# A change to a kernel

A Trainium2 kernel in raw Bass. Each change is traced through the code before it is run; then its result is given, and at the end why.

## The inputs

From the reference program:

~~~python
D_MODEL = 1024
BATCH = 1
SEQ = 512
DEPTH = 2
N_MIXERS = 2
HEAD_DIM = 128
N_MAIN_HEADS = 12
N_MEM_HEADS = 4
N_MEM = 256
INNER = (N_MAIN_HEADS + N_MEM_HEADS) * HEAD_DIM
MAIN_W = N_MAIN_HEADS * HEAD_DIM
MEM_W = N_MEM_HEADS * HEAD_DIM
RET_KEY_DIM = HEAD_DIM // 2
BLOCK_Q = 128
RET_CHUNK = 128
ROPE_BASE = 10000.0
EPS = 1e-6
NEG = -1e30
FOX_IN = 3 * MAIN_W + N_MAIN_HEADS + MEM_W + INNER
RET_IN = 2 * N_MAIN_HEADS * RET_KEY_DIM + MAIN_W + MEM_W + INNER
N_FOX = len(range(0, DEPTH, N_MIXERS))
N_RET = len(range(1, DEPTH, N_MIXERS))
DEPTH_2 = 1
GRID_W = 64
CTX_LEN = 256
D_HYENA = 512
D_GLA = D_MODEL - D_HYENA
GLA_HEADS = 4
GLA_DK = D_GLA // 2
GLA_DV = D_GLA
GLA_HEAD_DK = GLA_DK // GLA_HEADS
GLA_HEAD_DV = GLA_DV // GLA_HEADS
GATE_RANK = 16
GATE_NORMALIZER = 16.0
GLA_CHUNK = 64
SHORT_CONV = 3
FILTER_EMB = 33
FILTER_BANDS = (FILTER_EMB - 1) // 2
FILTER_HIDDEN = 64
FAST_DECAY_PCT = 0.3
SLOW_DECAY_PCT = 1.5
DECAY_TARGET = 1e-2
D_FF = 4 * D_MODEL
def setup_inputs(seed=0):
    out = dict(first_inputs(seed))
    for name, value in second_inputs(seed + 1).items():
        if name != "x":
            out[name + "_2"] = value
    return out
def setup_inputs(seed=0):
    import zlib
    import numpy as np
    out = dict(_drawn_inputs(seed))
    spreads = {}
    factors = {'mem_norm_g': 8.0,
     'ctx_2': 3.322,
     'c_ctx_2': 4.573,
     'conv_b_2': 4.389,
     'gk_w_fwd_2': 3.048,
     'gk_b_fwd_2': 8.0,
     'gk_w_bwd_2': 4.036,
     'gk_b_bwd_2': 8.0,
     'gla_norm_2': 8.0,
     'norm_mlp_2': 3.795}
    for name, (base, spread) in spreads.items():
        noise = np.random.default_rng([zlib.crc32(name.encode()), seed]).standard_normal(out[name].shape)
        drawn = base * np.exp(spread * noise) if base else spread * noise
        out[name] = __import__('jax').numpy.asarray(drawn.astype(out[name].dtype))
    for name, factor in factors.items():
        out[name] = (out[name] * factor).astype(out[name].dtype)
    return out
~~~

## The kernel

This version passes the check below. Parts that the changes do not touch are left out, as marked.

~~~python
import math
from contextlib import ExitStack
import numpy as np
import concourse.bass as bass
from concourse import mybir
ALU = mybir.AluOpType
ACT = mybir.ActivationFunctionType
AX = mybir.AxisListType
F32 = mybir.dt.float32
F32R = mybir.dt.float32r
BF16 = mybir.dt.bfloat16
U32 = mybir.dt.uint32
# ... lines 13 to 15 left out
T = 512
MAGIC = 12582912.0
# ... lines 18 to 31 left out
class Line:
# ... lines 33 to 42 left out
    def do(self, f, *a, after=(), **k):
        self.wait(*after)
        self.count.n += 1
        self.work.append((f, a, k, self.count.sem, 1))
        return (self.count, self.count.n)
    def dma(self, f, dst, src, count, after=()):
        self.wait(*after)
        count.n += 16
        self.work.append((f, (dst, src), {}, count.sem, 16))
        return (count, count.n)
# ... lines 53 to 60 left out
class Tiles(list):
    def __init__(self):
        super().__init__()
        self.high = []
class Bank:
    def __init__(self, ap):
        self.ap, self.free = ap, ()
# ... lines 68 to 135 left out
def build(nc, a, out, stack):
    V, S, G, PE, SP = nc.vector, nc.scalar, nc.gpsimd, nc.tensor, nc.sync
# ... lines 138 to 142 left out
    def at(name, shape, kb, dt=F32, extra=0):
        return nc.alloc_sbuf_tensor_at(name, shape, dt, offset=BASE + int(kb * KB) + extra)
    pe, dve, act, pool, sp = (Line(count("s_" + n)) for n in ("pe", "dve", "act", "pool", "sp"))
# ... lines 146 to 148 left out
    s_sw = [count("s_sw%d" % i) for i in range(2)]
    s_d = [count("s_d%d" % i) for i in range(2)]
    s_c = [count("s_c%d" % i) for i in range(10)]
    s_out = count("s_out")
    psum = stack.enter_context(nc.psum_tensor("banks", [128, 8, 512], F32))
# ... lines 154 to 156 left out
    X = at("X", [128, 8, T], 44)
    HH = at("HH", [128, 8, T], 60, F32R)
    HL = at("HL", [128, 8, T], 76, F32R)
# ... lines 160 to 175 left out
    eps, mod, modc = small["eps"], small["mod"], small["modc"]
    def P(name, i=0, n=1):
        o = PAR[name][0] + i
        return par[:, o:o + n]
    def copy(dst, src, after=()):
        return act.do(S.activation, dst, src, ACT.Copy, after=after)
    def copy_scaled(dst, src, scale, after=()):
        return act.do(S.activation, dst, src, ACT.Copy, scale=scale, after=after)
    def afn(dst, src, f, after=(), **k):
        return act.do(S.activation, dst, src, f, after=after, **k)
    def tt(dst, x, y, op, after=()):
        return dve.do(V.tensor_tensor, dst, x, y, op, after=after)
    def ts(dst, x, s1, s2, op0, op1=None, after=()):
        if op1 is None:
            return dve.do(V.tensor_scalar, dst, x, s1, None, op0, after=after)
        return dve.do(V.tensor_scalar, dst, x, s1, s2, op0, op1, after=after)
    def stt(dst, x, s, y, op0, op1, after=()):
        return dve.do(V.scalar_tensor_tensor, out=dst, in0=x, scalar=s, in1=y, op0=op0, op1=op1, after=after)
    def vcopy(dst, src, after=()):
        return dve.do(V.tensor_copy, dst, src, after=after)
    def mm(dst, w, x, start, stop, after=(), mark=False):
        f = pe.do if mark else pe.quiet
        return f(PE.matmul, dst, w, x, start=start, stop=stop, skip_group_check=True, after=after)
    def tr(dst, x, after=(), mark=False):
        f = pe.do if mark else pe.quiet
        return f(PE.transpose, dst, x, ident[:, :], after=after)
    bank = [Bank(psum[:, i, :]) for i in range(8)]
    lot = [0]
    def halves(t, h_dst, l_dst, after, bias=None):
        return low_half(t, h_dst, l_dst, high_half(t, h_dst, after, bias), after, bias)
    def high_half(t, h_dst, after, bias=None):
        if bias is None:
            return copy(h_dst, t, after=after)
        return afn(h_dst, t, ACT.Identity, bias=bias, after=after)
    def low_half(t, h_dst, l_dst, m, after, bias=None):
# ... lines 211 to 215 left out
        return tt(l_dst, t, h_dst.bitcast(F32), ALU.subtract, after=[m, *after])
# ... lines 217 to 247 left out
    def ada(g, k, s, m):
# ... lines 249 to 251 left out
        for w, c in targets:
            acc = ada_acc[w][:, :]
            if k == 0:
                m2 = ts(acc, raw[:, s, :], c[:, 0:1], None, ALU.mult, after=[m, *silu_c, *ada_free[w]])
            else:
                m2 = stt(acc, raw[:, s, :], c[:, k:k + 1], acc, ALU.mult, ALU.add, after=[m, ada_mark[w]])
            ada_mark[w] = m2
        raw_free[s] = [m2]
        if k == 7:
            at_u = st["take"] + 4
            later.append((at_u, ada_reduce(targets[0][0], mod[:, 8 * g:8 * g + 8], P("bada", 8 * g, 8))))
            if g < 2:
                later.append((at_u + 1, ada_reduce(targets[1][0], modc[:, 8 * g:8 * g + 8], P("bada", 8 * g, 8))))
    def split_next():
# ... lines 266 to 277 left out
        q = u % NW
        m1 = copy(wh[:, q, :], raw[:, s, :], after=[m, *w_free[q]])
        if u < 9:
            m2 = tt(wl[:, q, :], raw[:, s, :], wh[:, q, :].bitcast(F32), ALU.subtract, after=[m1, *w_free[q]])
        else:
            m2 = pool.do(G.tensor_tensor, wl[:, q, :], raw[:, s, :], wh[:, q, :].bitcast(F32), ALU.subtract, after=[m1])
        raw_free[s] = [m2]
        ready[u] = m1, m2
        load_raw()
        return True
    def take():
        u = st["take"]
        st["take"] += 1
        while st["nsplit"] <= u + 2 and split_next():
            pass
        while later and later[0][0] <= u:
            later.pop(0)[1]()
# ... lines 295 to 305 stand in the diff
                kk = kts[k]
                s0 = first and k == 0
                af = [mh, *([after.high[kk]] if halved else after)] + (list(b.free) if s0 else [])
                mm(b.ap[:, 0:n], wa, xh[:, kk, 0:n], s0, False, after=af)
                mm(b.ap[:, 0:n], wa, xl[:, kk, 0:n], False, False, after=[after[kk]] if halved else ())
            for k in range(4):
                wb = w[1][:, k, 128 * nt:128 * nt + 128]
                e = mm(b.ap[:, 0:n], wb, xh[:, kts[k], 0:n], False, last and k == 3, mark=(k == 3), after=[ml])
            banks[nt].done = e
        if slot is None:
            release(q, e)
    def tokens(xh, xl, nt_tok, kh, after, banks, slot=None):
        q, m = slot or take()
        w = [wh[:, q, :].rearrange("p (k n) -> p k n", k=4), wl[:, q, :].rearrange("p (k n) -> p k n", k=4)]
        for t in range(nt_tok):
            b = banks[t // 2]
            o = b.ap[:, 256 * (t % 2):256 * (t % 2) + 256]
            for k in range(4):
                kk = 4 * kh + k
                s0 = kh == 0 and k == 0
                af = [*m, *([after[kk]] if isinstance(after, Tiles) else after)] + (list(b.free) if s0 else [])
                ha, la = xh[:, kk, 128 * t:128 * t + 128], xl[:, kk, 128 * t:128 * t + 128]
                mm(o, ha, w[0][:, k, :], s0 and t % 2 == 0, False, after=af)
                mm(o, la, w[0][:, k, :], False, False)
# ... lines 330 to 339 stand in the diff
            q, m, e = tokens(xh, xl, n, kh, after, banks)
            release(q, e)
    def take_128():
        q, m = take()
        w = [wh[:, q, :].rearrange("p (k n) -> p k n", k=8), wl[:, q, :].rearrange("p (k n) -> p k n", k=8)]
        return q, m, w
    def slot_128(q, m, w, xh, xl, n, after, b):
        for k in range(8):
            hi, lo = ([after.high[k]], [after[k]]) if after else ((), ())
            mm(b.ap[:, 0:n], w[0][:, k, :], xh[:, k, 0:n], k == 0, False, after=[m[0], *hi, *b.free])
            mm(b.ap[:, 0:n], w[0][:, k, :], xl[:, k, 0:n], False, False, after=lo)
            e = mm(b.ap[:, 0:n], w[1][:, k, :], xh[:, k, 0:n], False, k == 7, mark=(k == 7), after=[m[1]])
        b.done = e
        return e
    C0 = 167.5
    T1, T2 = at("T1", [128, T], C0 + 30), at("T2", [128, T], C0 + 32)
    R = at("R", [128, T], C0 + 38)
    ACC = at("ACC", [128, T], C0 + 24)
    ACC2 = at("ACC2", [128, T], C0 + 22)
    one = eps[:, 1:2]
    M = {}
# ... lines 361 to 366 left out
    def add_square(t, n, first, after, acc=None, scale=1.0, name="acc"):
        acc = acc or ACC
        i, q, tf = temp()
        m = afn(q[:, 0:n], t, ACT.Square, after=[*after, *tf], scale=scale)
        if first:
            m = vcopy(acc[:, 0:n], q[:, 0:n], after=[m, *M.get(name + " free", [])])
        else:
            m = tt(acc[:, 0:n], acc[:, 0:n], q[:, 0:n], ALU.add, after=[m, M[name]])
        tfree[i] = [m]
        M[name] = m
    def last_square(t, after):
        i, q, tf = temp()
        M["last"] = i, q, afn(q[:, :], t, ACT.Square, after=[*after, *tf])
    def rstd(src, after, n, dim, dst, dst_free, b):
        last = M.pop("last", None)
        e = mm(b.ap[:, 0:n], ones[:, :], src, True, last is None, after=[*after, *b.free, M["cst"]], mark=True)
        if last:
            i, q, m = last
            e = mm(b.ap[:, 0:n], ones[:, :], q[:, 0:n], False, True, after=[m], mark=True)
            tfree[i] = [e]
        m = afn(dst, b.ap[:, 0:n], ACT.Ln, after=[e, M["eps"], *dst_free], scale=1.0 / dim, bias=eps[:, 0:1])
        b.free = [m]
        return e, afn(dst, dst, ACT.Exp, after=[m], scale=-0.5)
    def acc_rstd(n, free=(), b=bank[6]):
        e, m = rstd(ACC[:, 0:n], [M["acc"]], n, 1024, R[:, 0:n], [*M.get("R free", []), *free], b)
        M["acc free"] = [e]
        return m
    def normed(src, g, rm, n, xh, xl, after, bias=None, ks=range(8), before=None, scale=None):
        scale = scale or R
        ms, low = Tiles(), []
        def finish_low():
            i, *a = low.pop()
            if k < 2:
                lot[0] = 2
            ms.append(low_half(*a))
            tfree[i] = [ms[-1]]
        for k in ks:
            mb = [before(k)] if before else []
            i, t, tf = temp()
            m = stt(t[:, 0:n], src[:, k, 0:n], g(k), scale[:, 0:n], ALU.mult, ALU.mult, after=[rm, *tf, *after, *mb])
            b = None if bias is None else bias(k)
            mh = high_half(t[:, 0:n], xh[:, k, 0:n], [m, *after], b)
            ms.high.append(mh)
            if low:
                finish_low()
            low.append((i, t[:, 0:n], xh[:, k, 0:n], xl[:, k, 0:n], mh, [m, *after], b))
        if low:
            finish_low()
            M["R free"] = [m]
        return ms
    MX = at("MX", [128, 8, 256], 148)
    MH, ML = at("MH", [128, 8, 256], 124, F32R), at("ML", [128, 8, 256], 132, F32R)
    maskf = at("maskf", [128, 128], 183.5)
    RM = at("RM", [128, 1, 256], C0 + 8)
    m_par = sp.dma(SP.dma_start, par[:, :], a["par"], s_par)
    load_raw()
    m_xs = [sp.dma(SP.dma_start, X[:, 2 * i:2 * i + 2, :], a["xT"][:, 2 * i:2 * i + 2, :], s_x[i]) for i in range(4)]
    for _ in range(2):
        load_raw()
    m_cst = sp.dma(SP.dma_start, ident[:, :], a["cst"][:, 0:128], s_c[0])
    m_cst = sp.dma(SP.dma_start, ones[:, :], a["cst"][:, 128:256], s_c[0])
    m_cst = sp.dma(SP.dma_start, maskf[:, :], a["cst"][:, 256:384], s_c[0])
    M["cst"], M["par"] = m_cst, m_par
    m_mem = [sp.dma(SP.dma_start, MX[:, 4 * i:4 * i + 4, :], a["memT"][:, 4 * i:4 * i + 4, :], s_mem[i])
             for i in range(2)]
    for _ in range(NRAW - 3):
# ... lines 433 to 440 stand in the diff
    split_next()
    for k in range(8):
        scaled_halves(X, "g0", k, HH, HL, x_h, m_xs[k // 2])
    split_next()
    q, m, w = take_128()
    for k in range(8):
        add_square(X[:, k, :], T, k == 0, [m_xs[k // 2]])
    for k in range(8):
        scaled_halves(MX, "gm", k, MH, ML, mem_h, m_mem[k // 4])
    f_done = slot_128(q, m, w, HH, HL, T, x_h, bank[4])
    release(q, f_done)
    unit_f(HH, HL)
# ... lines 453 to 466 stand in the diff
    M["kv", 0], M["kv", 1] = [], []
    def mem_keys(l, j, b, beside=None):
        for kh in range(2):
            q, (mh, ml) = take()
            w = [v[:, q, :].rearrange("p (k n) -> p k n", k=4) for v in (wh, wl)]
            for nt in range(2):
                o = b.ap[:, 256 * nt:256 * nt + 256]
                for k in range(4):
                    kk = 4 * kh + k
                    s0 = kh == 0 and k == 0
                    wa = w[0][:, k, 128 * nt:128 * nt + 128]
                    mm(o, wa, MH[:, kk, :], s0 and nt == 0, False, after=[mh, mem_h.high[kk], *(b.free if s0 else ())])
                    mm(o, wa, ML[:, kk, :], False, False, after=[mem_h[kk]])
                for k in range(4):
                    e = mm(o, w[1][:, k, 128 * nt:128 * nt + 128], MH[:, 4 * kh + k, :], False, kh == 1 and k == 3,
                           after=[ml], mark=(k == 3))
            release(q, e)
            if kh == 0 and beside:
                beside()
        def keep():
            m = tt(km[l][:, 2 * j:2 * j + 2, :], b.ap.rearrange("p (n t) -> p n t", n=2), RM[:, 0:1, :].to_broadcast([128, 2, 256]),
                   ALU.mult, after=[e, M["rm"]])
            b.free = [m]
            M["kv", l].append(m)
        return keep
    def mem_values(l, j, b):
        unit_t(MH, ML, 2, mem_h, [b])
        for t in range(2):
            m = copy_scaled(vm[l][:, t, 256 * j:256 * j + 256], b.ap[:, 256 * t:256 * t + 256], rcol[:, t:t + 1],
                            [b.done, M["rm col"]])
        b.free = [m]
        M["kv", l].append(m)
    OFF = {0: 0, 1: T, 3: 896, 2: 1024}
    BK = {0: 2, 1: 3, 3: 3, 2: 4}
    Kt, Qt = at("Kt", [128, 2, T], C0), at("Qt", [128, 2, T], C0 + 4)
    Vt, Zt = at("Vt", [128, 4, 256], C0 + 8), at("Zt", [128, 2, T], C0 + 12)
    Sc, PT = at("Sc", [128, 1280], C0 + 16), at("PT", [128, 1280], C0 + 21)
    CB, CT = at("CB", [128, T], C0 + 26), at("CT", [128, T], C0 + 28)
    QSCALE = 1.0 / math.sqrt(128.0)
    mx, nmx, sm, rs = small["mx"], small["nmx"], small["sum"], small["rs"]
    def region(j):
        o = 0 if j != 3 else 384
        return bank[BK[j]], bank[BK[j]].ap[:, o:o + T - 128 * j]
    def gate_in(j, after, dst, r=None):
        i, t, tf = temp()
        if r is not None:
            m = tt(dst, bank[j].ap, r[0], ALU.mult, after=[bank[j].done, r[1], *after])
            bank[j].free = [m]
            m2 = afn(t[:, :], dst, ACT.Tanh, after=[m, *tf], scale=0.5)
            m = stt(dst, t[:, :], 1.0, dst, ALU.add, ALU.mult, after=[m2])
            tfree[i] = [m]
            return m
        m = afn(t[:, :], bank[j].ap, ACT.Tanh, after=[bank[j].done, *tf], scale=0.5)
        m = stt(dst, t[:, :], 1.0, bank[j].ap, ALU.add, ALU.mult, after=[m, *after])
        tfree[i] = [m]
        bank[j].free = [m]
        return m
    def store_v(after, r=None):
        es = []
        if r is not None:
            for t in range(4):
                es.append(copy_scaled(Vt[:, t, :], bank[t // 2].ap[:, 256 * (t % 2):256 * (t % 2) + 256], r[0][:, t:t + 1],
                                      [bank[t // 2].done, r[1], *after]))
                bank[t // 2].free = [es[-1]]
            M["v"] = es[-1:]
            return
        for t in range(2):
            dst, src = Vt[:, 2 * t:2 * t + 2, :], bank[t].ap.rearrange("p (t n) -> p t n", t=2)
            f = copy if t == 0 else vcopy
            es.append(f(dst, src, after=[bank[t].done, *after]))
            bank[t].free = [es[-1]]
        M["v"] = es
# ... lines 539 to 546 left out
    def finish(tile, gate, gm, e, b):
        i, t, tf = temp()
        m = stt(t[:, :], b.ap, 0.5, gate, ALU.mult, ALU.mult, after=[e, *gm, *tf])
        b.free = [m]
# ... lines 551 to 554 left out
    def mem_scores(l, h):
        S4 = Sm.rearrange("p (i m) -> p i m", i=4)
        for i in range(4):
            b = bank[2 + i // 2]
            e = mm(b.ap[:, 256 * (i % 2):256 * (i % 2) + 256], Qt[:, h % 2, 128 * i:128 * i + 128], km[l][:, h, :],
                   i % 2 == 0, i % 2 == 1, after=[M["q", h % 2], *M["kv", l], *b.free], mark=True)
            if i % 2:
                m = dve.do(V.tensor_reduce, mx[:, i - 1:i + 1], b.ap.rearrange("p (i m) -> p i m", i=2), AX.X, ALU.max,
                           after=[e, *M.get("mx free", [])])
        M["q read"] = e
        m = ts(nmx[:, 0:4], mx[:, 0:4], -1.0, None, ALU.mult, after=[m, *M.get("nmx free", [])])
        for i in range(4):
            b = bank[2 + i // 2]
            x = afn(S4[:, i, :], b.ap[:, 256 * (i % 2):256 * (i % 2) + 256], ACT.Exp, bias=nmx[:, i:i + 1],
                    accum_out=sm[:, i:i + 1], after=[m, *M.get("s read", []), *M.get("sm free", [])])
            if i % 2:
                b.free = [x]
        M["nmx free"] = [x]
        m = dve.do(V.reciprocal, rs[:, 0:4], sm[:, 0:4], after=[x])
        M["sm free"] = [m]
        for i in range(4):
            m2 = ts(S4[:, i, :], S4[:, i, :], rs[:, i:i + 1], None, ALU.mult, after=[m])
        M["s"] = m2
    def mem_turn(h):
        S4 = Sm.rearrange("p (i m) -> p i m", i=4)
        for j in range(2):
            b = bank[(4, 7)[j]]
            for i in range(4):
                e = tr(b.ap[:, 128 * i:128 * i + 128], S4[:, i, 128 * j:128 * j + 128],
                       after=[M["s"], *b.free], mark=(i == 3))
            M["pt", j] = (copy, vcopy)[j](PT[:, T * j:T * j + T], b.ap, after=[e, *M.get("pt readers", [])])
            b.free = [M["pt", j]]
        M["s read"] = [e]
    def mem_attend(l, h):
        b = bank[5]
        for j in range(2):
            e = mm(b.ap, vm[l][:, j, 128 * h:128 * h + 128], PT[:, T * j:T * j + T], j == 0, j == 1,
                   after=[M["pt", j], *M["kv", l], *b.free], mark=(j == 1))
        M["pt readers"] = [e]
        finish(12 + h, Zt[:, h % 2, :], [M["z", h % 2]], e, b)
    def project_out(l, steps):
        for n in range(4):
            for q, k in enumerate((12, 0, 4, 8)):
                deps = [M["oh", kk] for kk in range(k, k + 4)]
                features(OH, OL, range(k, k + 4), T, q == 0, q == 3, deps, bank[0:2])
                for f in steps.get((n, q), ()):
                    f()
            for j in range(2):
                t = 2 * n + j
# ... lines 604 to 613 stand in the diff
        b = bank[j]
        if r is not None:
            M["q", j] = stt(Qt[:, j, :], b.ap, scale, r[0], ALU.mult, ALU.mult, after=[b.done, r[1], *after])
            b.free = [M["q", j]]
# ... lines 618 to 646 stand in the diff
    keep0 = mem_keys(0, 0, bank[2], x_scale)
    RX, RXC = (R[:, :], M["rx"]), (rcol[:, 2:6], M["rx col"])
    for j in range(2):
        store_q(j, QSCALE, [], RX)
    keep1 = mem_keys(0, 1, bank[3])
    M["rm"], M["rm col"] = scales(ACC2, "accm", 256, RM[:, 0, :], 0, bank[6], bank[7])
    m = tt(CT[:, :], bank[4].ap, R[:, :], ALU.mult, after=[f_done, M["rx"]])
    bank[4].free = [m]
    m = afn(CB[:, :], CT[:, :], ACT.Abs, after=[m], bias=P("bf"))
    m2 = ts(CT[:, :], CT[:, :], P("bf"), 0.0, ALU.add, ALU.min, after=[m])
    m = afn(CB[:, :], CB[:, :], ACT.Exp, after=[m], scale=-1.0)
    keep0()
    keep1()
    for n, d in (("c", small["sc"]), ("cc", small["scc"])):
        m1 = afn(d[:, :], P(n, 0, 8), ACT.Tanh, after=[m_par], scale=0.5)
        m1 = ts(d[:, :], d[:, :], 1.0, 0.5, ALU.add, ALU.mult, after=[m1])
        silu_c.append(tt(d[:, :], d[:, :], P(n, 0, 8), ALU.mult, after=[m1, m_par]))
    vcopy(identb[:, :], ident[:, :], after=[m_cst])
    M["bf"] = vcopy(maskb[:, :], maskf[:, :])
    unit_f(HH, HL)
    m = afn(CB[:, :], CB[:, :], ACT.Ln, after=[m], bias=one)
    for j in range(2):
        M["z", j] = gate_in(j, [], Zt[:, j, :], RX)
    mem_scores(0, 0)
    m = tt(CB[:, :], CT[:, :], CB[:, :], ALU.subtract, after=[m, m2])
    m = dve.do(V.tensor_tensor_scan, CT[:, :], ones[:, 0:1].to_broadcast([128, T]), CB[:, :], 0.0, ALU.mult, ALU.add,
               after=[m])
    M["ct"] = m
    M["cb readers"] = [m]
    mem_values(0, 0, bank[5])
    mem_values(0, 1, bank[6])
    mem_turn(0)
    mem_scores(0, 1)
# ... lines 680 to 702 left out
    bank[6].free = [M["cq"]]
# ... lines 704 to 711 left out
    def fox_scores(h):
        j = h % 2
        cb = M["cb"]
        done = {}
# ... lines 716 to 722 left out
        done[2] = done[0]
        free = {2: [], 3: [], 4: []}
# ... lines 725 to 740 left out
        for i in (3, 2, 0, 1):
            s = Sc[:, OFF_S[i]:OFF_S[i] + 128 * (i + 1)]
            m2 = ts(s, s, rs[:, i:i + 1], None, ALU.mult, after=[m])
# ... lines 744 to 747 left out
    def fox_turn(h):
        for j in (0, 1, 3, 2):
# ... lines 750 to 755 left out
            bb, n, o0, js = (bank[2], T, 0, [0]) if j == 0 else (bank[3], T, T, [1, 3]) if j == 3 else (bank[4], 256, 1024, [2])
            m = (copy, vcopy)[j == 3](PT[:, o0:o0 + n], bb.ap[:, 0:n], after=[e, *M["pt readers"]])
            for x in js:
                M["pt", x] = m
            bb.free = [m]
        M["s read"] = [e]
    def main_attend(h, b):
        attend(h, lambda j: Vt[:, j, 128 * (h % 2):128 * (h % 2) + 128], b)
        M["pt readers"] = [M["pt read"]]
    def fox_attend(h):
        main_attend(h, bank[5])
        finish(h, Zt[:, h % 2, :], [M["z", h % 2]], M["o", h], bank[5])
    for p in range(6):
        unit_f(HH, HL)
        for j in range(2):
            M["k", j] = tt(Kt[:, j, :], bank[j].ap, R[:, :], ALU.mult, after=[bank[j].done, *([M["k read"]] if p else [])])
            bank[j].free = [M["k", j]]
        if p:
            fox_turn(2 * p - 1)
        else:
            mem_turn(3)
        unit_f(HH, HL)
        for j in range(2):
            store_q(j, QSCALE, [M["q read"]], RX)
        if p:
            fox_attend(2 * p - 1)
        else:
            mem_attend(0, 3)
        fox_scores(2 * p)
        unit_t(HH, HL)
        store_v([M["v read"]] if p else M["kv", 1], RXC)
        fox_turn(2 * p)
        unit_f(HH, HL)
        for j in range(2):
# ... lines 790 to 803 stand in the diff
    SQ = at("SQ", [128, T], C0 + 28)
    COS, SIN = at("COS", [128, T], 144), at("SIN", [128, T], 146)
    m_cos = sp.dma(SP.dma_start, COS[:, :], a["rot"][:, 0:T], s_c[1], after=[M["pe"]])
    m_cos = sp.dma(SP.dma_start, SIN[:, :], a["rot"][:, T:2 * T], s_c[1])
    d_free = [[M["pe"], M["x", 7]], [M["pe"], M["x", 7]]]
    M["d"] = {}
# ... lines 810 to 826 stand in the diff
        for b in range(4):
# ... lines 828 to 837 stand in the diff
        m1 = tt(t[:, :], KX[:, :], COS[:, :], ALU.mult, after=[mk, *tf])
        m2 = tt(KS_[:, :], KS_[:, :], SIN[:, :], ALU.mult, after=[sk])
# ... lines 840 to 907 stand in the diff
        e = mm(bank[2].ap, FW[:, l, :], fs["src"][:, :], True, True, after=[fs["m"], *bank[2].free], mark=True)
        m = ts(FH[:, :], bank[2].ap, P("fb", l), P("fr"), ALU.add, ALU.mult, after=[e, *loads])
        bank[2].free = [m]
        m2 = ts(FA[:, :], FH[:, :], 0.5 / math.pi, MAGIC, ALU.mult, ALU.add, after=[m])
        m2 = ts(FA[:, :], FA[:, :], MAGIC, None, ALU.subtract, after=[m2])
        m = stt(FH[:, :], FA[:, :], -TWO_PI_HI, FH[:, :], ALU.mult, ALU.add, after=[m2])
        m = stt(FH[:, :], FA[:, :], -TWO_PI_LO, FH[:, :], ALU.mult, ALU.add, after=[m])
        m = ts(FH[:, :], FH[:, :], PI_BELOW, -PI_BELOW, ALU.min, ALU.max, after=[m])
        fs["m"] = afn(FH[:, :], FH[:, :], ACT.Sin, after=[m])
# ... lines 917 to 924 stand in the diff
        fs["w"] = [m1]
        if t == 0:
            m1 = dve.do(V.memset, A1[0:1, :], 0.0, after=[m1])
        tt(UR[:, t, :], FA[:, :], A1[:, :], ALU.add, after=[m1, m0, M["v read"], M["z read"]])
        m = tt(US[:, t, :], FA[:, :], A1[:, :], ALU.subtract)
        for d, y in enumerate((FA, A1)):
            i, q, tf = temp()
            m = afn(q[:, :], y[:, :], ACT.Square, after=[m1, m0, *tf])
            if t == 0 and d == 0:
                m = vcopy(EN[:, :], q[:, :], after=[m])
            else:
                m = tt(EN[:, :], EN[:, :], q[:, :], ALU.add, after=[m, M["en"]])
            M["en"] = m
            tfree[i] = [m]
        fs["hp"].append(m)
    chs = small["tq"][:, 0:4]
    def filter_norm():
        for c in range(4):
            e = mm(bank[4].ap[:, c:c + 1], EN[:, 128 * c:128 * c + 128], ones[:, 0:1], c == 0, c == 3,
                   after=[M["en"], *bank[4].free], mark=(c == 3))
        m = afn(chs, bank[4].ap[:, 0:4], ACT.Ln, after=[e], bias=eps[:, 0:1])
        bank[4].free = [m]
# ... lines 947 to 953 stand in the diff
        steps[at_step] = [lambda i=i: filter_taps(i)]
    project_out(1, steps)
    m_hp, en_read = fs["hp"], fs["en"]
    PEL = bank[1].done
    FT, IT = at("FT", [128, 4, 2, 256], 124), at("IT", [128, 2, 2, T], 132)
    KS = at("KS", [128, 8, T], 140)
    UT = at("UT", [128, 4, T], 156)
    UK = at("UK", [128, 4, T], C0 + 16)
    X1 = at("X1", [128, 2, T], C0 + 26)
    m_ft = sp.dma(SP.dma_start, FT[:, :, :, :], a["dft"], s_c[4], after=[PEL])
    m_it = sp.dma(SP.dma_start, IT[:, :, :, :], a["idft"], s_c[8])
    gx, gxc, gx2, gfx = small["gx"], small["gxc"], small["gx2"], small["gfx"]
    m_gx = stt(gx[:, :], mod[:, 8:16], 1.0, P("gmix", 0, 8), ALU.add, ALU.mult, after=ada_done)
    stt(gx2[:, :], mod[:, 32:40], 1.0, P("gmlp", 0, 8), ALU.add, ALU.mult)
    tt(gfx[:, :], gx[:, :], P("gf", 0, 8), ALU.mult, after=[m_gx])
    M["gx"] = stt(gxc[:, :], modc[:, 8:16], 1.0, P("gmix", 0, 8), ALU.add, ALU.mult)
    e2 = mm(bank[7].ap, ones[:, :], ACC2[:, :], True, True, after=[M["acc2"], *bank[7].free], mark=True)
    rm = acc_rstd(T)
    i, t, tf = temp()
    m = tt(t[:, :], R[:, :], R[:, :], ALU.mult, after=[rm, *tf])
    m = tt(t[:, :], bank[7].ap, t[:, :], ALU.mult, after=[m, e2])
    bank[7].free, tfree[i] = [m], [m]
    R2 = at("R2", [128, T], C0 + 20)
    m = afn(R2[:, :], t[:, :], ACT.Ln, after=[m], scale=1.0 / 1024, bias=eps[:, 0:1])
    tfree[i] = [m]
    m = afn(R2[:, :], R2[:, :], ACT.Exp, after=[m], scale=-0.5)
    rm2 = tt(R2[:, :], R2[:, :], R[:, :], ALU.mult, after=[m])
    x_done = M["x", 7]
    def phases(x_cos, x_sin, ft, after, banks):
        es = []
        for n, (x, cs, k0) in enumerate(((x_cos, 0, 0), (x_cos, 0, 2), (x_sin, 1, 0), (x_sin, 1, 2))):
            b = banks[n]
            for k in (k0, k0 + 1):
                e = mm(b.ap, FT[:, k, cs, 128 * ft:128 * ft + 128], x[:, k, :], k == k0, k == k0 + 1,
# ... lines 988 to 990 left out
    banks = [bank[2:6], [bank[6], bank[7], bank[0], bank[1]]]
# ... lines 992 to 997 left out
    def beside(k):
        if k == 4:
            keep_spectrum(0)
        return rm2
# ... lines 1002 to 1008 left out
    bank[4].free = [M["k", 0, 2]]
# ... lines 1010 to 1018 left out
        bank[j].free = [m]
# ... lines 1020 to 1028 left out
        b.free = [M["uk", c]]
    x0, turns, x1_read = [], [], []
    for half in range(2):
# ... lines 1032 to 1039 left out
        for j in range(2):
            c = 2 * half + j
            i, t, tf = temp()
# ... lines 1043 to 1055 left out
    def times(b, k, after, dst=None):
# ... lines 1057 to 1062 left out
    def product(ft, banks, es):
# ... lines 1064 to 1066 left out
        for n, op, parts in ((2, ALU.add, ((ec, kez), (ez, kec), (oc, koz), (oz, koc))),
# ... lines 1068 to 1072 left out
            n1, t1, m1 = times(parts[1][0][0], parts[1][1], [parts[1][0][1]])
# ... lines 1074 to 1079 left out
            n2, t2, m2 = times(parts[2][0][0], parts[2][1], [parts[2][0][1]])
# ... lines 1081 to 1095 left out
    banks = [[bank[6], bank[7], bank[2], bank[3]], [bank[4], bank[5], bank[6], bank[7]]]
# ... lines 1097 to 1103 left out
    unit_f(HH, HL, banks=og_banks)
# ... lines 1105 to 1108 left out
    for c in range(4):
        b = bank[4 + c]
        for odd in range(2):
            for cs in range(2):
                for ft in range(2):
                    last = odd == 1 and cs == 1 and ft == 1
# ... lines 1115 to 1118 left out
    def hyena_out(c):
        b = bank[4 + c]
        i, t, tf = temp()
        m = afn(t[:, :].rearrange("p (n two) -> p two n", two=2), b.ap.rearrange("p (two n) -> p two n", two=2),
                ACT.Copy, after=[inverse[c], M["chs"], *tf], scale=chs[:, c:c + 1])
        b.free = [m]
# ... lines 1125 to 1133 left out
    GR, GW = at("GR", [128, T], 160), at("GW", [128, 2, 256], 162)
# ... lines 1135 to 1142 left out
    rm = acc_rstd(256, b=bank[4])
# ... lines 1144 to 1150 left out
        bank[j].free = [m]
# ... lines 1152 to 1164 left out
    bank[4].free = [m]
    g1 = dve.do(V.memset, GR[32:33, :], 1.0, after=[m])
    m = copy(GC[:, :], bank[5].ap[:, 0:256], after=[e])
    bank[5].free = [m]
    g2 = dve.do(V.memset, GC[32:33, :], 1.0, after=[m])
    def log_gates(b, src, t0, d, dst, ready):
# ... lines 1171 to 1173 left out
        i, t, tf = temp()
# ... lines 1175 to 1179 left out
        b.free = [m]
# ... lines 1181 to 1197 left out
        bank[j].free = [M["kT", j]]
    M["kc"] = copy(KC[:, :, :], bank[4].ap.rearrange("p (t n) -> p t n", t=2), after=[bank[4].done, *wide])
    bank[4].free = [M["kc"]]
# ... lines 1201 to 1210 left out
        bank[4].free = [M["vc", half]]
# ... lines 1212 to 1264 left out
        b.free = [m]
# ... lines 1266 to 1275 left out
    def gla_ends(i, d):
# ... lines 1277 to 1282 left out
        m2 = afn(x[:, :], b.ap, ACT.Exp, after=[e, *xf], scale=0.0625)
        b.free = [m2]
# ... lines 1285 to 1292 left out
        for n, (t, mk, s) in enumerate(seq):
# ... lines 1294 to 1298 left out
        b.free = [m]
# ... lines 1300 to 1307 left out
        b.free = [M["ss", d]]
# ... lines 1309 to 1313 left out
        last = 64 * c + (63 if d == 0 else 0)
        M["ss", d] = stt(SS[d][:, n + 1, :], SS[d][:, n, :], EP[d][:, last:last + 1], b.ap[:, 0:256],
                         ALU.mult, ALU.add, after=[e, M["ss", d], M["ep", d]])
        b.free = [M["ss", d]]
# ... lines 1318 to 1343 left out
        it, t, tf = temp()
# ... lines 1345 to 1355 left out
        it, t, tf = temp()
        m = stt(t[:, :], b.ap, 0.5, R[:, :], ALU.mult, ALU.mult, after=[m, *tf])
        b.free = [m]
# ... lines 1359 to 1394 left out
        for kh in range(2):
# ... lines 1396 to 1407 left out
    rm = acc_rstd(T)
# ... lines 1409 to 1444 left out
    rm = acc_rstd(T)
# ... lines 1446 to 1448 left out
    sp.wait(stored)
# ... lines 1450 to 1475 left out
    cos, sin = np.cos(ang), np.sin(ang)
# ... lines 1477 to 1497 left out
    fz = np.concatenate([z, np.tile(delta[None], (128, 1))], 1)
# ... lines 1499 to 1549 left out
    fo = np.zeros((128, 1024), f32)
# ... lines 1551 to 1570 left out
~~~

## The check

Each version is built for the chip and then run in the instruction-level simulator with its race detector on. The run must end, and the outputs must be finite and agree with the reference within bounds. A version can fail by a data race, a semaphore race, a deadlock, NaN or inf, wrong values, a read of memory that it has not written, or a refusal by the build. The simulator fills memory that was never written with NaN and refuses most reads of bytes that still belong to an earlier tile. The race detector takes semaphore waits and drains, with what follows from them, as order. Queue order serves between TensorE's matmuls and transposes, except in the row-tile case below; on another engine it does not order a compute instruction's write after an earlier compute instruction's read, whatever the distance. It also counts as data races, when nothing orders them, two engines on one PSUM bank and 32-partition quadrant, reads included; two matmuls from different row tiles of one tiling mode into one bank and quadrant; and two Pool instructions in which different Q7 cores both read or both write the same 16 partitions, the cores being counted from each operand's start partition. A wait on an engine's compute instruction covers its earlier compute instructions. Most reads of SBUF or PSUM bytes last written under another tensor's name are refused, padding included.

## Change 1, to the kernel above

~~~diff
--- before.py
+++ after.py
@@ -295,11 +295,23 @@
         return u % NW, ready[u]
     def release(q, m):
         w_free[q] = [m]
-    def features(xh, xl, kts, n, first, last, after, banks, slot=None):
+    def features(xh, xl, kts, n, first, last, after, banks, slot=None, by_k=False):
         q, (mh, ml) = slot or take()
         w = [wh[:, q, :].rearrange("p (k n) -> p k n", k=4), wl[:, q, :].rearrange("p (k n) -> p k n", k=4)]
         halved = isinstance(after, Tiles)
-        for nt in range(2):
+        if by_k:
+            for k in range(4):
+                kk = kts[k]
+                for nt in range(2):
+                    b, wa, wb = banks[nt], w[0][:, k, 128 * nt:128 * nt + 128], w[1][:, k, 128 * nt:128 * nt + 128]
+                    s0 = first and k == 0
+                    mm(b.ap[:, 0:n], wa, xh[:, kk, 0:n], s0, False, after=[mh, after.high[kk], *(b.free if s0 else ())])
+                    mm(b.ap[:, 0:n], wb, xh[:, kk, 0:n], False, False, after=[ml])
+                for nt in range(2):
+                    b, wa = banks[nt], w[0][:, k, 128 * nt:128 * nt + 128]
+                    e = mm(b.ap[:, 0:n], wa, xl[:, kk, 0:n], False, last and k == 3, mark=(k == 3), after=[after[kk]])
+                    b.done = e
+        for nt in range(0 if by_k else 2):
             b = banks[nt]
             for k in range(4):
                 wa = w[0][:, k, 128 * nt:128 * nt + 128]
@@ -330,10 +342,12 @@
                 e = mm(o, ha, w[1][:, k, :], False, kh == 1 and k == 3, mark=(k == 3))
             b.done = e
         return q, m, e
-    def unit_f(xh, xl, n=T, after=(), banks=None):
+    def unit_f(xh, xl, n=T, after=(), banks=None, by_k=False, beside=None):
         banks = banks or bank[0:2]
         for kh in range(2):
-            features(xh, xl, range(4 * kh, 4 * kh + 4), n, kh == 0, kh == 1, after, banks)
+            features(xh, xl, range(4 * kh, 4 * kh + 4), n, kh == 0, kh == 1, after, banks, by_k=by_k)
+            if kh == 0 and beside:
+                beside()
     def unit_t(xh, xl, n=4, after=(), banks=None):
         banks = banks or bank[0:2]
         for kh in range(2):
@@ -433,8 +447,8 @@
         load_raw()
     m = dve.do(V.memset, eps[:, 0:1], 1e-6)
     M["eps"] = dve.do(V.memset, one, 1.0)
-    def scaled_halves(src, g, k, xh, xl, ms, m_in):
-        m = copy_scaled(xh[:, k, :], src[:, k, :], P(g, k), [m_in, m_par])
+    def scaled_halves(src, g, k, xh, xl, ms, m_in, free=()):
+        m = copy_scaled(xh[:, k, :], src[:, k, :], P(g, k), [m_in, m_par, *free])
         ms.high.append(m)
         ms.append(stt(xl[:, k, :], src[:, k, :], P(g, k), xh[:, k, :].bitcast(F32), ALU.mult, ALU.subtract, after=[m]))
     x_h, mem_h = Tiles(), Tiles()
@@ -453,14 +467,14 @@
     for k in range(8):
         add_square(MX[:, k, :], 256, k == 0, [m_mem[k // 4]], ACC2, name="accm")
     rcol = small["tq"]
-    def scales(acc, name, n, dst, c, b, b2):
+    def scales(acc, name, n, dst, c, b, b2, free=()):
         e = mm(b.ap[:, 0:n], ones[:, :], acc[:, 0:n], True, True, after=[M[name], m_cst, *b.free], mark=True)
         w = n // 128
         for t in range(w):
             e2 = mm(b2.ap[:, t:t + 1], acc[:, 128 * t:128 * t + 128], ones[:, 0:1], t == 0, t == w - 1,
                     after=[*b2.free], mark=(t == w - 1))
         M[name + " free"] = [e2]
-        m = afn(dst, b.ap[:, 0:n], ACT.Ln, after=[e, M["eps"]], scale=1.0 / 1024, bias=eps[:, 0:1])
+        m = afn(dst, b.ap[:, 0:n], ACT.Ln, after=[e, M["eps"], *free], scale=1.0 / 1024, bias=eps[:, 0:1])
         m2 = afn(rcol[:, c:c + w], b2.ap[:, 0:w], ACT.Ln, after=[e2], scale=1.0 / 1024, bias=eps[:, 0:1])
         b.free, b2.free = [m], [m2]
         return afn(dst, dst, ACT.Exp, after=[m], scale=-0.5), afn(rcol[:, c:c + w], rcol[:, c:c + w], ACT.Exp, after=[m2], scale=-0.5)
@@ -604,10 +618,15 @@
                 m = tt(X[:, t, :], X[:, t, :], bank[j].ap, ALU.add, after=[bank[j].done, m_xs[t // 2]])
                 bank[j].free = [m]
                 M["x", t] = m
-                if l == 0 and t == 7:
-                    last_square(X[:, t, :], [m])
+                if l == 0:
+                    scaled_halves(X, "g1", t, HH, HL, h1, m, [M["h read"]])
                 else:
                     add_square(X[:, t, :], T, t == 0, [m, *M["pt readers"]])
+            if l == 0:
+                for t in (2 * n, 2 * n + 1):
+                    add_square(X[:, t, :], T, t == 0, [M["x", t], *M["pt readers"]])
+            for t in (2 * n, 2 * n + 1):
+                m = M["x", t]
                 if l == 1:
                     add_square(X[:, t, :], T, t == 0, [m, *M["pt readers"]], ACC2, P("gf", t), "acc2")
     def store_q(j, scale, after, r=None):
@@ -618,29 +637,6 @@
             return
         M["q", j] = afn(Qt[:, j, :], b.ap, ACT.Copy, after=[b.done, *after], scale=scale)
         b.free = [M["q", j]]
-    def layer_mem(l, hs, free):
-        unit_f(HH, HL, T, hs)
-        for j in range(2):
-            store_q(j, QSCALE, free)
-        mem_scores(l, 0)
-        unit_f(HH, HL, T, hs)
-        for j in range(2):
-            M["z", j] = gate_in(j, free, Zt[:, j, :])
-        mem_turn(0)
-        mem_scores(l, 1)
-        mem_attend(l, 0)
-        unit_f(HH, HL, T, hs)
-        for j in range(2):
-            store_q(j, QSCALE, [M["q read"]])
-        mem_turn(1)
-        mem_scores(l, 2)
-        mem_attend(l, 1)
-        unit_f(HH, HL, T, hs)
-        for j in range(2):
-            M["z", j] = gate_in(j, [M["z read"]], Zt[:, j, :])
-        mem_turn(2)
-        mem_scores(l, 3)
-        mem_attend(l, 2)
     Sm = Sc[:, 0:1024]
     def x_scale():
         M["rx"], M["rx col"] = scales(ACC, "acc", T, R[:, :], 2, bank[6], bank[7])
@@ -790,14 +786,14 @@
             M["z", j] = gate_in(j, [M["z read"]], Zt[:, j, :], RX)
         fox_attend(2 * p)
         fox_scores(2 * p + 1)
+    M["h read"] = bank[1].done
+    h1 = Tiles()
     project_out(0, {(0, 0): [lambda: fox_turn(11)], (0, 1): [lambda: fox_attend(11)]})
     M["R free"] = [M["v read"], M["z", 1]]
-    def next_h(g, bias=None, extra=()):
-        rm = acc_rstd(T)
-        return normed(X, g, rm, T, HH, HL, [M["x", 7], M["pe"], *extra], bias)
     M["pe"] = bank[1].done
-    hs = next_h(lambda k: P("g1", k))
-    QA, QB, KR = at("QA", [128, T], C0), at("QB", [128, T], C0 + 2), at("KR", [128, T], C0 + 4)
+    RS = at("RS", [128, T], C0 + 2)
+    QR, KR = at("QR", [128, T], C0), at("KR", [128, T], C0 + 4)
+    PT2 = [PT, at("PTodd", [128, 1280], 156)]
     QX, KX = at("QX", [128, T], C0 + 6), at("KX", [128, T], C0 + 16)
     QS, KS_ = at("QS", [128, T], C0 + 18), at("KSw", [128, T], C0 + 26)
     DT = [at("D%d" % i, [128, T], C0 + 34 + 2 * i) for i in range(2)]
@@ -810,17 +806,45 @@
     def load_d(h):
         if h < 12:
             M["d"][h] = sp.dma(SP.dma_start, DT[h % 2][:, :], a["dec"][h], s_d[h % 2], after=d_free[h % 2])
-    layer_mem(1, hs, [M["pe"]])
+    def ret_scale():
+        M["rx"], M["rx col"] = scales(ACC, "acc", T, RS[:, :], 2, bank[6], bank[7], [M["pe"]])
+    pe_done = [M["pe"]]
+    unit_f(HH, HL, T, h1, by_k=True, beside=ret_scale)
+    RX, RXC = (RS[:, :], M["rx"]), (rcol[:, 2:6], M["rx col"])
+    for j in range(2):
+        store_q(j, QSCALE, pe_done, RX)
+    mem_scores(1, 0)
+    unit_f(HH, HL)
+    for j in range(2):
+        M["z", j] = gate_in(j, pe_done, Zt[:, j, :], RX)
+    M["cos"] = tt(COS[:, :], COS[:, :], RS[:, :], ALU.mult, after=[m_cos, M["rx"]])
+    M["sin"] = tt(SIN[:, :], SIN[:, :], RS[:, :], ALU.mult)
+    mem_turn(0)
+    mem_scores(1, 1)
+    mem_attend(1, 0)
+    unit_f(HH, HL)
+    for j in range(2):
+        store_q(j, QSCALE, [M["q read"]], RX)
+    mem_turn(1)
+    mem_scores(1, 2)
+    mem_attend(1, 1)
+    unit_f(HH, HL)
+    for j in range(2):
+        M["z", j] = gate_in(j, [M["z read"]], Zt[:, j, :], RX)
+    mem_turn(2)
+    mem_scores(1, 3)
+    mem_attend(1, 2)
     for h in range(2):
         load_d(h)
-    m = dve.do(V.memset, QA[64:128, :], 0.0, after=[M["pe"], M["acc free"][0]])
-    M["zq"] = dve.do(V.memset, QB[0:64, :], 0.0)
     M["sk read"] = M["q read"]
+    def keep_q():
+        M["qx"] = copy(QX[:, :], bank[0].ap, after=[bank[0].done, M["sk read"], *M.get("qx free", [])])
+        bank[0].free = [M["qx"]]
     def rotate(p):
         fr = [M["sk read"], M["s read"][0]]
-        mq = copy(QX[:, :], bank[0].ap, after=[bank[0].done, *fr, *M.get("qx free", [])])
+        mq = M["qx"]
         mk = ts(KX[:, :], bank[1].ap, 0.125, None, ALU.mult, after=[bank[1].done, *fr, *M.get("kx free", [])])
-        bank[0].free, bank[1].free = [mq], [mk]
+        bank[1].free = [mk]
         for b in range(4):
             o, i = 32 * b, 32 * (b ^ 1)
             sq = sp.dma(SP.dma_start, QS[o:o + 32, :], QX[i:i + 32, :], s_sw[0], after=[mq, *M.get("kx free", [])])
@@ -828,10 +852,9 @@
             o, i = 32 * b, 32 * (b ^ 1)
             sk = sp.dma(SP.dma_start, KS_[o:o + 32, :], KX[i:i + 32, :], s_sw[1], after=[mk])
         i, t, tf = temp()
-        m1 = tt(t[:, :], QX[:, :], COS[:, :], ALU.mult, after=[mq, m_cos, *tf])
-        m2 = tt(QS[:, :], QS[:, :], SIN[:, :], ALU.mult, after=[sq])
-        tt(QA[0:64, :], t[0:64, :], QS[0:64, :], ALU.add, after=[m1, m2, M["sk read"], M["zq"]])
-        M["q"] = tt(QB[64:128, :], t[64:128, :], QS[64:128, :], ALU.add)
+        m1 = tt(t[:, :], QX[:, :], COS[:, :], ALU.mult, after=[mq, M["cos"], *tf])
+        m2 = tt(QS[:, :], QS[:, :], SIN[:, :], ALU.mult, after=[sq, M["sin"]])
+        M["q"] = tt(QR[:, :], t[:, :], QS[:, :], ALU.add, after=[m1, m2, M["sk read"], M["acc free"][0]])
         tfree[i] = [M["q"]]
         M["qx free"] = [M["q"]]
         i, t, tf = temp()
@@ -840,68 +863,94 @@
         M["k"] = tt(KR[:, :], t[:, :], KS_[:, :], ALU.add, after=[m1, m2])
         tfree[i] = [M["k"]]
         M["kx free"] = [M["k"]]
-    def ret_scores(h):
-        qx = (QA, QB)[h % 2]
+    PLACE = {0: (2, 0, 5, 0), 1: (3, 0, 4, 0), 3: (3, 384, 4, 384), 2: (2, 0, 5, 0)}
+    def ret_scores(p):
         e = {}
-        for j in (0, 1, 3, 2):
-            b, o = region(j)
-            e[j] = mm(o, KR[:, 128 * j:128 * j + 128], qx[:, 128 * j:T], j != 3, True,
-                      after=[M["q"], M["k"], *b.free], mark=True)
-        M["sk read"] = e[2]
-        e[1] = e[3]
-        for j in (0, 1, 3, 2):
-            b, o = region(j)
+        def one(j, odd):
+            i, o = PLACE[j][2 * odd:2 * odd + 2]
+            rows = slice(64 * odd, 64 * odd + 64)
+            e[j, odd] = mm(bank[i].ap[:, o:o + T - 128 * j], KR[rows, 128 * j:128 * j + 128], QR[rows, 128 * j:T], j != 3,
+                           True, after=[M["q"], M["k"], *bank[i].free], mark=True)
+        def keep(j, odd):
+            i, o = PLACE[j][2 * odd:2 * odd + 2]
             n = T - 128 * j
-            M["pt", j] = tt(PT[:, OFF[j]:OFF[j] + n], o, DT[h % 2][:, 0:n], ALU.mult,
-                            after=[e[j], M["d"][h], *M["pt readers"]])
+            M["pt", j, odd] = tt(PT2[odd][:, OFF[j]:OFF[j] + n], bank[i].ap[:, o:o + n], DT[odd][:, 0:n], ALU.mult,
+                                 after=[e[j, odd], M["d"][2 * p + odd], *M["pt readers", odd]])
             if j != 1:
-                b.free = [M["pt", j]]
-        d_free[h % 2] = [M["pt", 2]]
-        load_d(h + 2)
+                bank[i].free = [M["pt", j, odd]]
+        for js in ((0,), (1, 3), (2,)):
+            for odd in range(2):
+                for j in js:
+                    one(j, odd)
+                for j in js:
+                    e[j, odd] = e[js[-1], odd]
+            for odd in range(2):
+                for j in js:
+                    keep(j, odd)
+        M["sk read"] = e[2, 1]
+        for odd in range(2):
+            d_free[odd] = [M["pt", 2, odd]]
+            load_d(2 * p + 2 + odd)
     def ret_attend(h):
         b = bank[(5, 7)[h % 2]]
-        main_attend(h, b)
+        for j in range(4):
+            n = T - 128 * j
+            e = mm(b.ap[:, 128 * j:T], Vt[:, j, 128 * (h % 2):128 * (h % 2) + 128], PT2[h % 2][:, OFF[j]:OFF[j] + n],
+                   j == 0, j == 3, after=[M["pt", j, h % 2], *M["v"], *b.free], mark=(j == 3))
+        M["o", h] = M["v read"] = e
+        M["pt readers", h % 2] = M["pt readers"] = [e]
     def ret_square(h):
         b = bank[(5, 7)[h % 2]]
         M["sq"] = afn(SQ[:, :], b.ap, ACT.Square, after=[M["o", h], *M.get("sq free", [M["pe"]])])
+    def ret_rstd(h):
+        e, M["rn"] = rstd(SQ[:, :], [M["sq"]], T, 128, R[:, :], M["R free"], bank[6])
+        M["sq free"] = [e]
     def ret_norm(h):
-        e, m = rstd(SQ[:, :], [M["sq"]], T, 128, R[:, :], M["R free"], bank[6])
-        M["sq free"] = [e]
+        m = M["rn"]
         m = tt(R[:, :], R[:, :], Zt[:, h % 2, :], ALU.mult, after=[m, M["z", h % 2]])
         finish(h, R[:, :], [m], m, bank[(5, 7)[h % 2]])
         M["R free"] = [M["z read"]]
+    def even_norm(p):
+        ret_rstd(2 * p)
+        ret_norm(2 * p)
     for p in range(6):
-        unit_f(HH, HL)
+        unit_f(HH, HL, beside=(lambda: even_norm(p - 1)) if p else None)
         if p:
             ret_attend(2 * p - 1)
+            keep_q()
         else:
+            keep_q()
             mem_turn(3)
             mem_attend(1, 3)
         rotate(p)
         if p:
             ret_square(2 * p - 1)
         unit_t(HH, HL)
-        store_v([M["v read"]])
+        store_v([M["v read"]], RXC)
+        if p:
+            ret_rstd(2 * p - 1)
+        else:
+            M["pt readers", 0] = M["pt readers", 1] = M["pt readers"]
+        ret_scores(p)
         if p:
             ret_norm(2 * p - 1)
-        ret_scores(2 * p)
         unit_f(HH, HL)
         for j in range(2):
-            M["z", j] = gate_in(j, [M["z read"]], Zt[:, j, :])
+            M["z", j] = gate_in(j, [M["z read"]], Zt[:, j, :], RX)
         ret_attend(2 * p)
         ret_square(2 * p)
-        ret_scores(2 * p + 1)
-        ret_norm(2 * p)
+    even_norm(5)
     UR, US = at("UR", [128, 4, T], C0), at("US", [128, 4, T], C0 + 8)
     FW = at("FW", [128, 3, 128], C0 + 18)
     FO, FH, EN = at("FO", [128, 1024], 156), at("FH", [128, T], 160), at("EN", [128, T], 162)
     FA, FZ, DEL = at("FA", [128, T], C0 + 26), at("FZ", [128, T], C0 + 34), at("DEL", [128, T], C0 + 36)
     A1 = at("A1", [128, T], C0 + 16)
-    loads = [M["pt", 2], M["sk read"], M["k"]]
+    loads = [M["pt", 2, 1], M["sk read"], M["k"]]
     sp.dma(SP.dma_start, FW[:, :, :], a["fw"], s_c[2], after=loads)
     m_f = sp.dma(SP.dma_start, FZ[:, :], a["fz"][:, 0:T], s_c[2])
-    m_fo = sp.dma(SP.dma_start, FO[:, :], a["fo"], s_c[3])
-    m_fo = sp.dma(SP.dma_start, DEL[:, :], a["fz"][:, T:2 * T], s_c[3])
+    m_del = sp.dma(SP.dma_start, DEL[:, :], a["fz"][:, T:2 * T], s_c[3])
+    def load_fo():
+        fs["fo"] = sp.dma(SP.dma_start, FO[:, :], a["fo"], s_d[0], after=[M["v read"]])
     fs = {"src": FZ, "m": m_f, "hp": []}
     W = FZ
     def filter_layer(l):
@@ -917,8 +966,8 @@
         fs["src"], fs["w"] = FH, [e]
     def filter_taps(t):
         es = [mm(bank[2 + d].ap, FH[:, 128 * t:128 * t + 128], FO[:, T * d:T * d + T], True, True,
-                 after=[fs["m"], m_fo, *bank[2 + d].free], mark=True) for d in range(2)]
-        m_w = afn(W[:, :], DEL[:, :], ACT.Exp, after=[m_fo, *fs["w"]], scale=P("nt", t))
+                 after=[fs["m"], fs["fo"], *bank[2 + d].free], mark=True) for d in range(2)]
+        m_w = afn(W[:, :], DEL[:, :], ACT.Exp, after=[m_del, *fs["w"]], scale=P("nt", t))
         m0 = tt(FA[:, :], bank[2].ap, W[:, :], ALU.mult, after=[es[0], m_w, *fs["hp"][-1:]])
         m1 = tt(A1[:, :], bank[3].ap, W[:, :], ALU.mult, after=[es[1], m_w])
         bank[2].free, bank[3].free = [m0], [m1]
@@ -947,7 +996,7 @@
         m = afn(chs, chs, ACT.Exp, after=[m], scale=-0.5)
         M["chs"] = ts(chs, chs, 4.0 / 1024.0, None, ALU.mult, after=[m])
         fs["en"] = e
-    steps = {(0, 0): [lambda: ret_attend(11), lambda: ret_square(11)], (0, 1): [lambda: ret_norm(11)], (3, 1): [filter_norm]}
+    steps = {(0, 0): [lambda: ret_attend(11), lambda: ret_square(11)], (0, 1): [lambda: ret_rstd(11), lambda: ret_norm(11), load_fo], (3, 1): [filter_norm]}
     for i, at_step in enumerate(((1, 0), (1, 1), (1, 2))):
         steps[at_step] = [lambda i=i: filter_layer(i)]
     for i, at_step in enumerate(((2, 0), (2, 1), (2, 2), (3, 0))):
~~~

### Trace

**Step 1. Inventory, in diff order.**
- `features`: a new `by_k` order into banks 0 and 1, waiting on `after.high[kk]` and `after[kk]`.
- `unit_f`: passes `by_k` and calls `beside` after the first half.
- `scaled_halves` and `scales`: an extra `free` wait list.
- `project_out`: layer 0 writes `HH`/`HL` chunk by chunk under `M["h read"]`; squares go to `ACC`, and `last_square` is gone there.
- `layer_mem` and `next_h` are removed. `RS` is new at C0+2, `QR` at C0, and `PTodd` at 156 KB (5 KB).
- The memory part is inlined with `RX`/`RXC`; `COS` and `SIN` are multiplied by `RS`.
- `keep_q` takes the `QX` copy out of `rotate`.
- `ret_scores(p)`: 64-row matmuls, even heads into banks 2 and 3, odd heads into banks 5 and 4.
- `ret_attend`, `ret_rstd`, `even_norm`: reordered.
- `FO` load moves to a step, on `s_d[0]`.

**Step 2. `by_k` arithmetic.** For kh=0, k=0, nt=0: start with `wa`·`xh`, add `wb`·`xh`, the same for bank 1, then `wa`·`xl` in both. For kh=1, k=3 the last low matmul has stop and mark, and `b.done = e` follows. All three products occur for each of 8 chunks, and each bank gets one start. The weights come under `mh` and `ml`. Correct.

**Step 3. Are `HH`/`HL` overwritten too early in `project_out(0)`?** `M["h read"] = bank[1].done` is taken after the p=5 gate unit, whose last matmul is bank 1's. The ACT copy waits on it; the `stt` into `HL` waits on that copy. `project_out` itself reads `OH`/`OL`, which coexist with `HH`/`HL` throughout the fox layer. Closed.

**Step 4. `ACC` and `PT` overlap** (`ACC` C0+24 to 26, `PT` C0+21 to 26). In layer 0 the squares carry `*M["pt readers"]`, set by `fox_attend(11)` at (0,1), before the first square after (0,3). Later `mem_turn(0)` writes `PT` after its transposes, which stand behind `scales` on TensorE; completion there covers earlier matmuls. Closed.

**Step 5. `RS`.** Its bytes were `Kt`'s second half. The `Ln` write waits `[M["pe"]]`, set before `ret_scale` runs. Readers are DVE ops behind `M["rx"]`. `UR` reuses the bytes at `filter_taps`, whose wait on `M["z read"]` comes from the late norm; the printed part of `finish` puts its DVE op after the last gate. `rcol[:, 2:6]` is rewritten by ACT after `e2`; earlier ACT reads of it fed `M["v"]`, on which the fox attends presumably wait (lines 539-546 are left out). No fault printed here.

**Step 6. Row tiles in `ret_scores`.** Rows 0-63 write banks 2 and 3, rows 64-127 write banks 5 and 4. The Trainium skill's PSUM page warns that different row tiles must not share a bank at once; `PLACE` keeps them apart. In group (1, 3), j=1 starts the bank over columns 0:384, and j=3 writes 384:512 without start onto cleared bits, so it overwrites. `e[j, odd] = e[js[-1], odd]` keeps DVE out until both matmuls end. j=2 waits for `M["pt", 0, odd]` through `free`. For p=1, bank 5 holds head 0's output until `even_norm(0)` runs as `beside`, whose `finish` sets `b.free`; odd scores then wait on it. Correct.

**Step 7. `PTodd`, `FO`, `FH`.** `PTodd` spans 156 to 161 KB, `FO` 156 to 160, `FH` 160 to 162. `load_fo` runs at (0,1) and waits on `M["v read"]`, by then head 11's matmul. `FH` is first written after `e` of `filter_layer(0)` at (1,0), later on TensorE. On `s_d[0]`, heads 0 to 10 bring 96 and `FO` makes 112; head 10's load was awaited by its scores before head 11's attend. Closed. Earlier occupants of 156 KB are not in the printed lines.

**Step 8. `keep_q` and the waits removed with it.** Before, `QX` waited on `*fr`, with `fr = [M["sk read"], M["s read"][0]]`. Now:
`M["qx"] = copy(QX[:, :], bank[0].ap, after=[bank[0].done, M["sk read"], *M.get("qx free", [])])`.
The `s read` wait is gone. Is `QX` itself safe? It lies at C0+6 to 8 over `Qt[:, 1, :]`, last read by `mem_scores(1, 3)`; `M["sk read"] = M["q read"]` covers that. `QX` is safe.

**Step 9. Who else relied on that wait?** In `rotate`:
`sq = sp.dma(SP.dma_start, QS[o:o + 32, :], QX[i:i + 32, :], s_sw[0], after=[mq, *M.get("kx free", [])])`.
`QS` is at C0+18 to 20. `Sm = Sc[:, 0:1024]` is at C0+16 to 20, so `QS` covers `S4[:, 2, :]` and `S4[:, 3, :]`.

First trip, p=0: `unit_f`, `keep_q()`, `mem_turn(3)`, `mem_attend(1, 3)`, `rotate(0)`. `mem_turn(3)` transposes read `S4[:, i, 128 * j:...]` for i=0..3 on TensorE, and set `M["s read"]`. "kx free" does not exist yet, so each `sq` DMA waits on `mq` alone.

`mq` waits on `bank[0].done`, from `unit_f`, queued before the transposes, and on `mem_scores(1, 3)`'s score matmul, earlier still. Neither covers the transposes. Nor does anything there cover the DVE `ts` writes of `S4` that produce `M["s"]`.

**Step 10. Could another route order it?** Commands on SP emitted before `mem_turn(3)`, such as raw loads from `take`, can only wait on marks that already existed. After `mem_turn(3)`, the printed SP commands begin with these `sq` DMAs; `mem_turn` and `mem_attend` take no unit, and the printed part of `finish` has no DMA. `mk` does wait on `s read`, but it is a DVE instruction and `sq` does not wait on it; only `sk` does. So the write of `QS` and the transposes' read of `Sm` are unordered.

**Step 11. Later trips.** At p=1 "kx free" is the DVE `KR` result of p=0, made after `mk`, and `Sm` has no further readers. Only p=0 is exposed.

**Step 12. Remaining places.** `M["sin"]` has no list but follows `M["cos"]`'s wait on DVE, and `m_cos` counts both loads. `M["pt readers", 0/1]` is set at p=0 before `ret_scores(0)`. `QR` waits on `M["acc free"]` and on `sk read`.

**Step 13. Weighing.** The arithmetic and the bank placement hold. The missing wait in `keep_q` leaves four DMAs into `QS` unordered with TensorE reads and DVE writes of `Sm` at p=0. That is an absent edge on every schedule. If the DMA also lands before a transpose, the read would meet bytes under another name, but that depends on timing. The forecast is a data race in `rotate(0)`.

Verdict before the run: it fails with a data race (chance of passing: 5 in 100).

### Result

The version failed with a data race.

~~~text
RaceCondition: Single-core race (core 0)
WRITE(QS_109) without proper synchronization with prior op READ(Sc_99) which is PE instruction #3114, but this WRITE is only synchronized with PE instructions through #3099. The current op is SDMA packets on HWDGE queue of SP (qSPDynamicHW) engines 0,1,2,3,4,5,6,7,8,9,10,11,12,13,14,15 (#181 on engine 0).
Prior Instruction I-3646 :  PE Matmult out=[dt.float32@banks_set+2304:[[4096, 128], [1, 128]]] in=[dt.float32@ident_61_set:[[128, 128], [1, 128]], dt.float32@Sc_99_set+512:[[1280, 128], [1, 128]]] start_tensor_calc=True stop_tensor_calc=True is_transpose=True tile_size=(128, 128) tile_position=(0, 0) 
Current Instruction I-13898 :  SP DMACopy wait:S[s_act]>=349 out=[dt.float32@QS_109_set:[[512, 32], [1, 512]]] in=[dt.float32@QX_107_set+16384:[[512, 32], [1, 512]]] queue=qSPDynamicHW mode=Copy oob_is_err=True cce_op=AluOpType.bypass single_packet=False ant_dge_precooked=False  update:S[s_sw0]+=16
~~~

## Trying a fix

Step 9 found this fault: the message's `QS_109` write is an `sq` DMA in `rotate(0)`, its `Sc_99` read a transpose of `mem_turn(3)`. Waiting only on `s_act` brings order through PE #3099, while the transpose is #3114. `sq` needs `*fr`; waiting in `keep_q` would use an older mark.

~~~diff
--- before.py
+++ after.py
@@ -848,5 +848,5 @@
         for b in range(4):
             o, i = 32 * b, 32 * (b ^ 1)
-            sq = sp.dma(SP.dma_start, QS[o:o + 32, :], QX[i:i + 32, :], s_sw[0], after=[mq, *M.get("kx free", [])])
+            sq = sp.dma(SP.dma_start, QS[o:o + 32, :], QX[i:i + 32, :], s_sw[0], after=[mq, *fr, *M.get("kx free", [])])
         for b in range(4):
             o, i = 32 * b, 32 * (b ^ 1)
~~~

When `rotate(0)` runs, `M["s read"]` is the mark of the last transpose of `mem_turn(3)`. Waiting on it covers the earlier transposes, which themselves waited on `M["s"]`, so the DVE writes of `Sm` are ordered too. The early `QX` copy stays. No count or space changes, and the transposes need no later SP command, so no deadlock is expected. The main risk is a second fault hidden behind this one, perhaps around `PTodd`, whose earlier occupants are not printed. Chance of passing: 82 in 100.

The patched version passed the check.

The run confirms that the wait on `*fr` closes the reported pair and that no second fault shows; the patched version was not run on a chip. It cures the fault and keeps the early `QX` copy. It gives up only the overlap of the `QS` DMAs with the transposes of `mem_turn(3)`. `M["sk read"]`, also in `fr`, was already covered through `mq`.

## Why change 1 failed

The deciding rule is the check's: between engines, semaphore waits and drains, with what follows from them, count as order. Before the change, `mq` waited on `*fr`, and `sq` inherited that wait through `mq`. A chip is exposed too: the Trainium skill's architecture page says engines run in parallel and unsynchronised access to the same memory is a real hazard.

The trace in hindsight. Steps 8 to 10 decided it: the dropped `s read` wait, the overlap of `QS` with `Sm`, and the lack of another route at p=0. The message confirms the transpose pair. Step 13 is loose in placing the missing wait in `keep_q`: at p=0 `M["s read"]` there is still the mark of `mem_turn(2)`, so the wait has to be taken in `rotate`.

The claim in steps 9 and 13 that the DVE writes of `Sm` are unordered too is not settled: the message names only the PE read, and the SP waits of `load_raw` and the end of `finish` (lines 551 to 554), either of which may order those writes before the DMAs, stand in left-out lines. Step 5 rested on left-out lines for the fox attends, and step 7 left earlier occupants of 156 KB open; the patched version passes the check with both unchanged.

To carry over. When an instruction is moved and loses a wait, check the later accesses that were ordered only through it, such as a DMA into another buffer overlapping one still being read.
